# A change to a kernel

A Trainium2 kernel in raw Bass. Each change is traced through the code before it is run; then its result is given, and at the end why.

## The inputs

From the reference program:

~~~python
D_MODEL = 1024
BATCH = 1
SEQ = 1024
DEPTH = 2
CTX_LEN = 256
GRID_W = 64
HEAD_DIM = 64
ROPE_BASE = 10000.0
EPS = 1e-6
NEG_INF = -1e30
ATTN_SCALE = HEAD_DIM ** -0.5
Q_BLOCK = 128
N_EVEN = (DEPTH + 1) // 2
N_ODD = DEPTH // 2
A_HEADS = 8
A_KV_HEADS = 2
A_GROUP = A_HEADS // A_KV_HEADS
WINDOW = 128
A_WIDTH = A_HEADS * HEAD_DIM
B_HEADS = 4
B_VDIM = 2 * HEAD_DIM
B_WIDTH = B_HEADS * B_VDIM
EVEN_SPLITS = (A_WIDTH, A_KV_HEADS * HEAD_DIM, A_KV_HEADS * HEAD_DIM, A_WIDTH,
               B_HEADS * 2 * HEAD_DIM, B_HEADS * 2 * HEAD_DIM, B_WIDTH, B_WIDTH)
EVEN_IN = sum(EVEN_SPLITS)
G_HEADS = 4
G_DK = (D_MODEL // 2) // G_HEADS
G_DV = D_MODEL // G_HEADS
G_RANK = 16
G_TAU = 16.0
G_CHUNK = 64
ODD_SPLITS = (G_HEADS * G_DK, G_HEADS * G_DK, G_HEADS * G_DV, G_HEADS * G_DV, G_RANK, G_RANK)
ODD_IN = sum(ODD_SPLITS)
DEPTH_2 = 1
CHUNK = 64
N_META = 16
POOL_GROUPS = 4
POOL_WINDOWS = (2, 4, 8, 16)
POOL_WIDTH = D_MODEL // 4
CONV_WIDTH = D_MODEL // 4
def setup_inputs(seed=0):
    out = dict(first_inputs(seed))
    for name, value in second_inputs(seed + 1).items():
        if name != "x":
            out[name + "_2"] = value
    return out
def setup_inputs(seed=0):
    import zlib
    import numpy as np
    out = dict(_drawn_inputs(seed))
    spreads = {}
    factors = {'a_q_norm': 8.0,
     'a_k_norm': 8.0,
     'a_sink': 8.0,
     'b_q_norm': 4.919,
     'b_k_norm': 5.105,
     'b_lambda_q1': 44.842,
     'b_lambda_k1': 4.551,
     'b_lambda_q2': 3.817,
     'b_lambda_k2': 2.972,
     'b_subln': 3.238,
     'gla_ba_f': 3.615,
     'gla_ba_b': 3.732,
     'norm1_g_2': 3.06,
     'pool_b_2': 23.271,
     'conv_b_2': 17.583,
     'conv_ln_g_2': 17.068,
     'conv_ln_b_2': 29.606,
     'router_g_b_2': 17.62,
     'router_e_b_2': 41.978,
     'final_g_2': 8.013,
     'norm2_g_2': 6.32}
    for name, (base, spread) in spreads.items():
        noise = np.random.default_rng([zlib.crc32(name.encode()), seed]).standard_normal(out[name].shape)
        drawn = base * np.exp(spread * noise) if base else spread * noise
        out[name] = jnp.asarray(drawn.astype(out[name].dtype))
    for name, factor in factors.items():
        out[name] = (out[name] * factor).astype(out[name].dtype)
    return out
~~~

## The kernel

This version passes the check below. Parts that the changes do not touch are left out, as marked.

~~~python
from contextlib import ExitStack
import itertools
import numpy as np
import concourse.bass as bass
from concourse import mybir
F32 = mybir.dt.float32
F32R = mybir.dt.float32r
BF16 = mybir.dt.bfloat16
ALU = mybir.AluOpType
ACT = mybir.ActivationFunctionType
AX = mybir.AxisListType.X
P = 128
D = 1024
# ... lines 14 to 24 left out
SCALE = HD ** -0.5
# ... lines 26 to 30 left out
NTT = T // P
# ... lines 32 to 100 left out
ROUTE_WIDTHS = [("before", P), ("tile_end", 7), ("tile_at", 16), ("spare_off", 16), ("tile_no", 15), ("bound", NTILE + 1), ("column", P),
                ("token_hi", 2 * NTT), ("token_lo", 1), ("order", 4)]
# ... lines 103 to 123 left out
        self.eng, self.sem, self.n = eng, sem, 0
# ... lines 125 to 134 left out
    def sem(name):
        if not name.startswith("gp_"):
            mine.append(ctx.enter_context(nc.semaphore(f"{name}_{nc_tag(nc)}")))
            return mine[-1]
        return nc.alloc_semaphore(f"{name}_{nc_tag(nc)}")
# ... lines 140 to 149 left out
def load_exp_ln(nc):
    nc.scalar.preload_act_table_set("natural_log_exp_and_others")
# ... lines 152 to 163 left out
def setup_phase(nc, E, dram):
    with ExitStack() as ctx:
        sb, ps, sem = phase(nc, ctx)
# ... lines 167 to 179 left out
        load_exp_ln(nc)
# ... lines 181 to 191 left out
        def _(eng):
# ... lines 193 to 195 left out
            eng.activation(sg[:], col(E.par, PARAM_AT, "cond"), ACT.Exp, scale=-1.0).then_inc(asteps, 1)
# ... lines 197 to 202 left out
            for i in range(KD):
                if i == KD - 1:
                    eng.wait_ge(rows_done, 1)
                    eng.activation(rows[:, 0:2 * 512], rows_p[:, 0:2, :].rearrange("p b n -> p (b n)"),
                                   ACT.Copy).then_inc(rows_ready, 1)
# ... lines 208 to 283 left out
def gemm_phase(nc, E, wts, jobs, feed, adaln=None, decay_rows=None, spill=None, restore=None, sums=False, branch=None):
    with ExitStack() as ctx:
        sb, ps, sem = phase(nc, ctx)
# ... lines 287 to 306 left out
        if feed.norm is not None:
            rstd = feed.norm.sums_of
            ss_done, mean_ready, rstd_ready = sem("square_sums_done"), sem("square_mean_ready"), sem("norm_rstd_ready")
            load_exp_ln(nc)
# ... lines 311 to 358 left out
        if "rope" in kinds:
            load_exp_ln(nc)
# ... lines 361 to 381 left out
        if "decay" in kinds:
# ... lines 383 to 386 left out
            load_exp_ln(nc)
# ... lines 388 to 463 left out
        def _(eng):
            def round_w(w):
                if w >= wts.loaded:
                    eng.wait_ge(w_in[w % NSTG], 16 * (w // NSTG + 1 - (w % NSTG < wts.loaded)))
                eng.activation(whi[:, w % 2, :], stage[:, w % NSTG, :], ACT.Copy).then_inc(w_hi, 1)
# ... lines 469 to 478 left out
            def out_high(i, t, src):
# ... lines 480 to 482 left out
                eng.activation(outb[:, turn[i] % 2, 0, off:off + n].bitcast(F32R), src, ACT.Copy).then_inc(out_hi, 1)
            def roots(i):
                for t, (off, n) in enumerate(jobs[i].tiles):
# ... lines 486 to 489 left out
                    eng.activation(rs[:, 0:n], aux[0][:, 0:n], ACT.Ln, scale=1.0 / HD, bias=E.eps[:]).then_inc(ms_ready, 1)
                    eng.wait_ge(ms_ready, r + 1)
                    eng.activation(rs[:, 0:n], rs[:, 0:n], ACT.Exp, scale=-0.5).then_inc(rs_ready, 1)
# ... lines 493 to 499 left out
            def mean_root(t):
                off, n = feed.tiles[t]
                eng.wait_ge(ss_done, t + 1)
                eng.activation(rstd(off, n), acc[1][:, t, 0:n], ACT.Ln, scale=1.0 / D, bias=E.eps[:]).then_inc(mean_ready, 1)
                eng.wait_ge(mean_ready, t + 1)
                eng.activation(rstd(off, n), rstd(off, n), ACT.Exp, scale=-0.5).then_inc(rstd_ready, 1)
            def operand_high(i):
# ... lines 507 to 514 left out
                if shift is None:
                    eng.activation(dst, x, ACT.Copy).then_inc(fed_hi, 1)
# ... lines 517 to 544 left out
            for i, j in enumerate(jobs):
                if sums and i >= 1:
                    squares(i - 1)
                if adaln is not None and i == 2:
                    eng.wait_ge(cond_in, 16)
                    eng.activation(ring[:], cond[:], ACT.Exp, scale=-1.0).then_inc(cond_exp, 1)
# ... lines 551 to 558 left out
                for t, (off, n) in enumerate(j.tiles):
# ... lines 560 to 571 left out
                    elif j.kind == "pool":
# ... lines 573 to 575 left out
                        eng.activation(work[:, j.a.f, META + off:META + off + n], src, ACT.Copy).then_inc(free[i % NA], 1)
# ... lines 577 to 579 left out
                    elif j.kind == "rope":
# ... lines 581 to 586 left out
                        eng.activation(xg[:, off:off + n], src, ACT.Copy, scale=j.a.gain).then_inc(free[i % NA], 1)
# ... lines 588 to 591 left out
                    elif j.kind == "gate" and j.a.last:
                        eng.wait_ge(gated, 4 * j.a.f + 2 + t + 1)
                        eng.activation(halves(j.a.hi[:, j.a.f, off:off + n]), merged(t, n), ACT.Copy).then_inc(m_hi, 1)
# ... lines 595 to 598 left out
                if branch is not None and i == 34:
                    eng.wait_ge(var_done, 1)
                    for t in range(2):
                        ins = eng.activation(work[:, 2, XC[t]], side[t][:], ACT.Ln, scale=1.0 / 256, bias=E.eps[:])
                    ins.then_inc(mean_sq_ready, 1)
                    eng.wait_ge(mean_sq_ready, 1)
                    eng.activation(work[:, 2, META:META + T], work[:, 2, META:META + T], ACT.Exp, scale=-0.5).then_inc(root_ready, 1)
# ... lines 606 to 610 left out
                if j.kind == "decay":
# ... lines 612 to 614 left out
                    eng.activation(fa[:], fa[:], ACT.Exp, scale=-1.0).then_inc(f_act, 1)
# ... lines 616 to 1015 left out
def attention_phase(nc, E, NT, chunks, mode, inputs, restore=()):
    diff, fox, sink = mode == "diff", mode == "fox", mode == "sink"
    with ExitStack() as ctx:
        sb, ps, sem = phase(nc, ctx)
# ... lines 1020 to 1030 left out
        on = sb("o_n", [P, 4, 2, P])
# ... lines 1032 to 1036 left out
        NTB = 2 if SBK + SB1 < 6 else 1
# ... lines 1038 to 1041 left out
        (scored, maxed, exped, sinked, w_ready, t_done, pv_done, on_ready, out_ready, rows_in, steps) = (
            sem(n) for n in ("scored", "max_ready", "exp_ready", "sink_ready", "diff_ready", "transposed",
                             "pv_done", "o_n_ready", "out_ready", "gp_rows_loaded", "dve_steps"))
# ... lines 1045 to 1050 left out
        load_exp_ln(nc)
# ... lines 1052 to 1094 left out
        def _(eng):
            def load(dst, x, loaded):
                eng.dma_start(dst, x).then_inc(loaded, 16)
            for c, ch in enumerate(chunks):
# ... lines 1099 to 1105 left out
                if c >= 2:
                    eng.wait_ge(out_ready, outs_before[c - 1])
# ... lines 1108 to 1115 left out
        def _(eng):
            def gated(m):
# ... lines 1118 to 1124 left out
                eng.tensor_tensor(o, o, gate[:, c % 2, u.q0:u.q0 + n], ALU.mult).then_inc(out_ready, 1)
            def store(c):
                for m in range(outs_before[c], outs_before[c + 1]):
                    gated(m)
                eng.wait_ge(out_ready, outs_before[c + 1])
# ... lines 1130 to 1166 left out
        def _(eng):
            def copy(out, in_):
                return eng.activation(out, in_, ACT.Copy)
            def exps(i, n):
                c, u = units[i]
                for q, a in softmaxes(i)[n:n + 1]:
# ... lines 1173 to 1177 left out
                    for h in range(u.rows):
                        at = part_of(u, h)
                        ins = eng.activation(pr[:, q % 4, at], S[s_of[q]][:, at], ACT.Exp, bias=st[:, q % 4, 1, h:h + 1],
                                             scale=SCALE, accum_out=st[:, q % 4, 2, h:h + 1])
# ... lines 1182 to 1185 left out
            def root(i):
# ... lines 1187 to 1199 left out
                eng.activation(r, r, ACT.Ln, scale=1.0 / P, bias=E.eps[:]).then_inc(ms_ready, 1)
                eng.wait_ge(ms_ready, i + 1)
                eng.activation(r, r, ACT.Exp, scale=-0.5).then_inc(root_ready, 1)
            def output_copy(m):
# ... lines 1204 to 1211 left out
                eng.activation(oT[:, c % 2, u.q0:u.q0 + n], TB[g % NTB][:, 0:n], ACT.Copy,
                               scale=E.subln[:]).then_inc(copied[g % NTB], 1)
# ... lines 1214 to 1443 left out
def wide_attention_phase(nc, E, NT, units, keys, values, sink, consts, into=None, ahead=(), early={}):
    with ExitStack() as ctx:
        sb, ps, sem = phase(nc, ctx)
# ... lines 1447 to 1470 left out
        (pre_done, max_done, es_in, es_ready, rows_ready, t_done, t_copied, st_done, exped, pv_done, ln_ready, root_ready,
         o_read, out_ready, v_in, keys_set, q_set, ones_set, nsc_ready, sel_in, sel_ready, cleared, steps) = (sem(n) for n in (
             "pre_scores_done", "max_done", "sink_in", "sink_exp_ready", "rows_ready", "transposed", "transposed_copied",
             "scores_t_done", "exp_ready", "pv_done", "log_sum_ready", "recip_ready", "o_read", "out_ready",
# ... lines 1475 to 1479 left out
        load_exp_ln(nc)
# ... lines 1481 to 1524 left out
        def _(eng):
# ... lines 1526 to 1555 left out
            def load_gate(n):
                if n >= 3:
                    eng.wait_ge(out_ready, n - 2)
# ... lines 1559 to 1588 left out
        def _(eng):
# ... lines 1590 to 1596 left out
            for n, u in enumerate(units):
                eng.wait_ge(out_ready, n + 1)
# ... lines 1599 to 1603 left out
        def _(eng):
            def exps(n, b):
# ... lines 1606 to 1610 left out
                eng.activation(pT[0:w, q % 3, c0:512], ST[q % 2][0:w, c0:512], ACT.Exp, scale=SCALE).then_inc(exped, 1)
            def root(n):
# ... lines 1613 to 1619 left out
                eng.activation(r, r, ACT.Exp, scale=-1.0).then_inc(root_ready, 1)
            def output_high(n):
                u, (rows, _) = units[n], rows_of(n)
                eng.wait_ge(o_read, n + 1)
                eng.activation(halves(into[0][rows, u.out[0], u.out[1]]), fout[n % 2][rows], ACT.Copy).then_inc(o_hi, 1)
# ... lines 1625 to 1627 left out
            def copy_rows(n):
                eng.wait_ge(t_done, t_no["rows", n] + 1)
                eng.activation(q2[64:64 + R, n % QS, :], TR[0:R, :], ACT.Copy).then_inc(t_copied, 1)
# ... lines 1631 to 1650 left out
        def _(eng):
# ... lines 1652 to 1679 left out
            def output(n):
                s = n % 3
                eng.wait_ge(root_ready, n + 1)
                if fox:
                    rows, _ = rows_of(n)
                    if n >= 2:
                        eng.wait_ge(out_ready, n - 1)
# ... lines 1687 to 1695 left out
                eng.tensor_tensor(o, o, gate[:, s, :], ALU.mult).then_inc(out_ready, 1)
            def output_low(n):
# ... lines 1698 to 1700 left out
                eng.tensor_tensor(lo, fout[n % 2][rows], hi.bitcast(F32), ALU.subtract).then_inc(out_ready, 1)
# ... lines 1702 to 1855 left out
def gla_phase(nc, E, dram):
    with ExitStack() as ctx:
        sb, ps, sem = phase(nc, ctx)
# ... lines 1859 to 1888 left out
        load_exp_ln(nc)
# ... lines 1890 to 1920 left out
        def _(eng):
            chain = Chain(eng, asteps)
            def log1p(g):
# ... lines 1924 to 1928 left out
                chain(eng.activation(A, A, ACT.Exp, scale=-1.0))
                eng.activation(A, A, ACT.Ln, bias=1.0).then_inc(ln_done, 1)
            def exps(g):
                M, A, CUM = M2[:, g % 2, :], A2[:, g % 2, :], CUM2[:, g % 2, :]
                eng.wait_ge(cum_done, g + 1)
                eng.activation(dec[:, g % 4, :], bl[:, g % 4, :], ACT.Exp, scale=ISC)
                eng.activation(A[:, 0:T], CUM[:, 0:T], ACT.Exp, scale=ISC)
                chain(eng.activation(M, M, ACT.Exp, scale=ISC))
                eng.activation(CUM[:, 0:T], CUM[:, 0:T], ACT.Exp, scale=-ISC).then_inc(e_done, 1)
            def copy_group(h, i):
                eng.wait_ge(t_done, TG * h + i + 1)
                if i < NVG:
                    if i == 0 and h >= 2:
                        eng.wait_ge(o_done, NX * (h - 1))
                    ins = eng.activation(v[:, h % 2, 2 * i:2 * i + 2, :].rearrange("p b f -> p (b f)"), TR[:], ACT.Copy)
                else:
# ... lines 1945 to 1948 left out
                    ins = eng.activation(K2T[:, d, 4 * j:4 * j + nb, :].rearrange("p b f -> p (b f)"), TR[:, 0:nb * P], ACT.Copy)
                ins.then_inc(t_copied, 1)
            def out(h, p):
# ... lines 1952 to 1955 left out
                eng.activation(OX[:, h % 2, :, p * P:(p + 1) * P],
                               OPB[n % 2][:, 0:256].rearrange("p (e c) -> p e c", e=2), ACT.Copy).then_inc(o_copied, 1)
# ... lines 1958 to 1964 left out
            def root(h, t):
# ... lines 1966 to 1968 left out
                eng.activation(rs[:], Z[:, t, :], ACT.Ln, scale=1.0 / GDV, bias=E.eps[:]).then_inc(ms_ready, 1)
                eng.wait_ge(ms_ready, 2 * h + t + 1)
                eng.activation(rs[:], rs[:], ACT.Exp, scale=-0.5).then_inc(rs_done, 1)
# ... lines 1972 to 2220 left out
                        z(2 * h + 2 + n // 5)
                    for d in range(2):
                        state(h, n, d)
                att(h, 0)
                for p in range(NX):
                    if p + 1 < NX:
                        att(h, p + 1)
                    if more:
                        group(h + 1, p)
                    o(h, p)
                    if h >= 1 and p in (1, 3):
                        sum_squares(h - 1, p // 2)
                if more:
                    for i in range(NX, TG):
                        group(h + 1, i)
            for t in range(2):
                sum_squares(GH - 1, t)
def chunk_order(d, nx, nctx):
    if d == 0:
        return [nx + c for c in range(nctx)] + list(range(nx))
    return [nx + c for c in reversed(range(nctx))] + list(reversed(range(nx)))
def moe_phase(nc, E, dram):
    with ExitStack() as ctx:
        sb, ps, sem = phase(nc, ctx)
        NS, R = 5, 8
        flat = E.X[:].rearrange("p k n -> p (k n)")
        NU_ROWS = 3
        rows_of = [sb(f"token_rows{i}", [P, D])[:] for i in range(1)]
        xs = flat[:, 8 * D:10 * D].rearrange("p (t n) -> p t n", n=D)
        yt = flat[:, 0:2 * D].rearrange("p (t n) -> p t n", n=D)
        yg = flat[:, 2 * D:8 * D].rearrange("p (t r n) -> p t r n", r=2, n=D)
        ht = sb("h_tokens", [P, NTT, D])
        fgain = sb("final_rows", [P, D])
        rows_of += [fgain[:]]
        stage = sb("expert_stage", [P, NS, D])
        rows_of += [stage[:, NS - 1, :]]
        whi, wlo = sb("expert_hi", [P, R, D], F32R), sb("expert_lo", [P, R, D], F32R)
        uhi, ulo = sb("slots_hi", [P, 2, D], F32R), sb("slots_lo", [P, 2, D], F32R)
        silu_hid = sb("silu_hidden", [P, 4, EH])
        silu, hid = silu_hid[:, 0:2, :], silu_hid[:, 2:4, :]
        lgt = silu_hid[0:20, :, :].rearrange("p a n -> p (a n)")
        hhi, hlo = sb("hidden_hi", [P, 2, EH], F32R), sb("hidden_lo", [P, 2, EH], F32R)
        wr, rc = sb("router_w", [P, KD, 20]), sb("route_consts", [P, ROUTE_N])
        ss, rstd, fss, frs = (sb(n, [P, NTT]) for n in ("sum_sq", "rstd", "final_sum_sq", "final_rstd"))
        lg = sb("logits", [P, NTT, 20])
        first = sb("first", [P, NTT, 4])
        ge, sel_t, tok_at, col_hot = (
            flat[:, 2 * D + 512 * a:2 * D + 512 * b].rearrange("p (i n) -> p i n", i=2 * NTT) for a, b in ((0, 1), (1, 2), (2, 3), (3, 5)))
        sel_t, tok_at, col_hot = sel_t[:, :, 0:NTILE], tok_at.bitcast(BF16)[:, :, 0:2 * NTILE], col_hot.bitcast(BF16)
        tile_no, column = sb("slot_tile_no", [P, 2 * NTT]), sb("slot_column", [P, 2 * NTT])
        before_b, ones_b, msum_b = sb("before_b", [P, P], BF16), sb("ones_b", [P, P], BF16), sb("mask_b", [P, NTT, NE], BF16)
        inv_f, inv = sb("slot_token_f", [P, NTILE]), sb("slot_token", [P, NTILE], mybir.dt.uint32)
        s1, s2, t4, ex, gs = (sb(n, [P, NTT, 4]) for n in ("sel1", "sel2", "tmp4", "ex", "gsel"))
        m, rem, sm, gw, v1, v2 = (sb(n, [P, NTT]) for n in ("m", "rem", "sm", "gw", "v1", "v2"))
        m1, m2, slot, tmp = (sb(n, [P, NTT, NE]) for n in ("mask1", "mask2", "slot", "slot_tmp"))
        cw = sb("comb_w", [P, 2, NTT])
        cnt, over, incl, adj = (sb(n, [P, NE]) for n in ("count", "spare", "spare_sum", "spare_at"))
        cmp = sb("count_over", [P, NE, 7])
        sl = sb("slot_of", [P, 2, NTT])
        second_f, place = sb("second_choice", [P, NTILE]), sb("slot_place", [P, NTILE], mybir.dt.uint32)
        tcmp = flat[0:1, 2 * D + 2560:2 * D + 2560 + NSPARE * NE].rearrange("p (s e) -> p s e", e=NE)
        tsum, texp = sb("spare_count", [1, NSPARE]), sb("spare_expert", [1, NSPARE], mybir.dt.int32)
        TX, YP = ps("slots_t", [P, D]), ps("expert_out", [P, D])
        UP, HT = [ps(f"expert_up{i}", [P, 512]) for i in range(2)], ps("hidden_t", [P, 512])
        LG, LGT, POS, INV, CNT = HT[:, 0:NTT * 20], UP, UP[1], UP[0], HT[:, 256:256 + NE]
        TF = [TX, YP]
        wr_in, small_in, wr_ready, t_done, copied, squared, ms_ready, rs_ready, half_done, half_copied, logits_done = (
            sem(n) for n in ("router_loaded", "small_loaded", "router_ready", "transposed", "copied", "squared",
                             "mean_square_ready", "rstd_ready", "logits_t_done", "logits_t_copied", "logits_done"))
        x_in, x_out, masks_ready, pos_done, places_ready, inverse_done, inverse_ready, experts_ready, u_ready = (
            sem(n) for n in ("exp_in", "exp_out", "masks_ready", "positions_done", "places_ready", "inverse_done",
                             "inverse_ready", "experts_ready", "u_ready"))
        u_stored = [sem(f"token_rows_stored{i}") for i in range(NU_ROWS)]
        w_in = [sem(f"expert_loaded{i}") for i in range(NS)]
        w_hi, w_lo, used = sem("expert_hi_ready"), sem("expert_lo_ready"), sem("expert_used")
        u_hi, u_lo, h_t, silu_done, h_ready, h_hi, h_lo, y_ready = (sem(n) for n in (
            "slots_hi_ready", "slots_lo_ready", "hidden_t_done", "silu_done", "hidden_ready", "hidden_hi_ready",
            "hidden_lo_ready", "expert_out_ready"))
        slots_cleared, fgain_in = sem("slots_cleared"), sem("final_gain_loaded")
        xs_in, y_out = [sem(f"gp_slots_loaded{i}") for i in range(2)], [sem(f"gp_expert_stored{i}") for i in range(2)]
# ... lines 2301 to 2306 stand in the diff
        for j in range(NTILE + 1):
            if j < NTILE:
                first_up[j] = len(units)
                units += [(j, i) for i in range(4)]
            if j >= 1:
                first_down[j - 1] = len(units)
                units += [(j - 1, i) for i in (4, 5)]
        NU = len(units)
        ahead = {}
        for j in range(NTILE + 1):
            end = first_up[j + 1] if j + 1 < NTILE else first_down[NTILE - 1] if j + 1 == NTILE else NU
            start = first_up[j] if j < NTILE else first_down[NTILE - 1]
            ahead[j] = [n for n in range(start + R, end + R) if n < NU]
        def gain_of(k):
            return col(E.par, PARAM_AT, "norm2", k)
        @block.sync
        def _(eng):
            eng.dma_start(wr[:], dram["router_w"]).then_inc(wr_in, 16)
            eng.dma_start(rc[:], dram["route"]).then_inc(small_in, 16)
            expert = {}
            for n, (j, i) in enumerate(units):
                if n == NS - 1:
                    for t in range(NTT):
                        eng.wait_ge(u_ready, t + 1)
                        eng.dma_start(dram["normed"][P * t:P * t + P, :], rows_of[t % NU_ROWS]).then_inc(u_stored[t % NU_ROWS], 16)
                    for s in range(NU_ROWS):
                        eng.wait_ge(u_stored[s], 16 * ((NTT - s + NU_ROWS - 1) // NU_ROWS))
                    eng.dma_start(fgain[:], dram["final_row"].to_broadcast([P, D])).then_inc(fgain_in, 16)
                if n >= NS:
                    eng.wait_ge(w_lo, n - NS + 1)
                if j < NE:
                    src = dram["exp_w"][j][:, D * i:D * i + D]
                else:
                    if j == NE and i == 0:
                        eng.wait_ge(experts_ready, 1)
                    if i == 0:
                        expert[j] = eng.value_load(texp[0:1, j - NE:j - NE + 1], min_val=0, max_val=NE - 1)
                    src = dram["exp_w"][bass.ds(expert[j], 1)].rearrange("e p n -> p (e n)")[:, D * i:D * i + D]
                eng.dma_start(stage[:, n % NS, :], src).then_inc(w_in[n % NS], 16)
            def expert_rows(t):
                rows = dram["expert_out"][:, :].rearrange("(r t p) n -> t p r n", r=2, p=P)
                eng.dma_start(yg[:, t % 3, :, :], rows[t]).then_inc(y_in[t % 3], 16)
            eng.wait_ge(t_done, NTT + NTILE)
            for b in range(2):
                eng.wait_ge(y_out[b], 16 * ((NTILE - b + 1) // 2))
            for t in range(3):
                expert_rows(t)
            for t in range(NTT):
                if t + 3 < NTT:
# ... lines 2356 to 2361 stand in the diff
        def _(eng):
            def slots_in(j):
                if j >= 2:
                    eng.wait_ge(t_done, NTT + j - 1)
                eng.indirect_dma_start(
                    out=xs[:, j % 2, :], out_offset=None, in_=dram["normed"][:, :],
                    in_offset=bass.IndirectOffsetOnAxis(ap=inv[:, j:j + 1], axis=0),
                    bounds_check=T - 1, oob_is_err=False).then_inc(xs_in[j % 2], 16)
            def expert_out(j):
                eng.wait_ge(y_ready, j + 1)
                eng.indirect_dma_start(
                    out=dram["expert_out"][:, :], out_offset=bass.IndirectOffsetOnAxis(ap=place[:, j:j + 1], axis=0),
                    in_=yt[:, j % 2, :], in_offset=None, bounds_check=2 * T - 1, oob_is_err=False).then_inc(y_out[j % 2], 16)
            for s in range(NU_ROWS):
                eng.wait_ge(u_stored[s], 16 * ((NTT - s + NU_ROWS - 1) // NU_ROWS))
            eng.wait_ge(t_done, NTT)
            eng.wait_ge(half_done, 2)
            eng.memset(xs, 0.0).then_inc(slots_cleared, 1)
            eng.wait_ge(slots_cleared, 1)
            eng.wait_ge(inverse_ready, 1)
            slots_in(0)
            slots_in(1)
            for j in range(NTILE + 2):
                if j + 2 < NTILE:
                    slots_in(j + 2)
                if j == 2:
# ... lines 2388 to 2393 stand in the diff
                eng.wait_ge(w_in[n % NS], 16 * (n // NS + 1))
                if n >= R:
                    eng.wait_ge(used, n - R + 1)
                i = units[n][1]
                if i < 4:
                    for q in range(2):
                        c = slice(512 * q, 512 * q + 512)
                        ins = eng.activation(whi[:, n % R, c], stage[:, n % NS, c], ACT.Copy, scale=gain_of(2 * i + q))
                else:
                    ins = eng.activation(whi[:, n % R, :], stage[:, n % NS, :], ACT.Copy)
                ins.then_inc(w_hi, 1)
            def slots_hi(j):
                eng.wait_ge(t_done, NTT + j + 1)
                eng.activation(uhi[:, j % 2, :], TX[:], ACT.Copy).then_inc(u_hi, 1)
            for t in range(NTT):
                eng.wait_ge(copied, t + 1)
                if t >= 2:
                    eng.wait_ge(squared, t - 1)
                eng.activation(uhi[:, t % 2, :], ht[:, t, :], ACT.Square, accum_out=ss[:, t:t + 1]).then_inc(squared, 1)
            eng.wait_ge(squared, NTT)
            eng.activation(rstd[:], ss[:], ACT.Ln, scale=1.0 / D, bias=E.eps[:]).then_inc(ms_ready, 1)
            eng.wait_ge(ms_ready, 1)
            eng.activation(rstd[:], rstd[:], ACT.Exp, scale=-0.5).then_inc(rs_ready, 1)
            def half(h):
                eng.wait_ge(half_done, h + 1)
                eng.activation(lgt[:, 512 * h:512 * h + 512], LGT[h][0:20, :], ACT.Copy).then_inc(half_copied, 1)
            def scaled(t):
                if t >= NU_ROWS:
                    eng.wait_ge(u_stored[t % NU_ROWS], 16 * (t // NU_ROWS))
                eng.activation(rows_of[t % NU_ROWS], ht[:, t, :], ACT.Copy, scale=rstd[:, t:t + 1]).then_inc(u_ready, 1)
            eng.wait_ge(rs_ready, 1)
            round_w(0)
            half(0)
            scaled(0)
            round_w(1)
            for t in (1, 2):
                scaled(t)
            half(1)
            scaled(3)
            for n in range(2):
                eng.wait_ge(x_in, n + 1)
                eng.activation(ex[:], t4[:], ACT.Exp).then_inc(x_out, 1)
            for t in range(4, NTT):
                scaled(t)
            for n in range(2, R):
                round_w(n)
            slots_hi(0)
            for j in range(NTILE + 2):
                if j >= 2:
                    eng.wait_ge(used, first_down[j - 2] + 2)
                    if j >= 4:
                        eng.wait_ge(y_out[j % 2], 16 * ((j - 2) // 2))
                    eng.activation(yt[:, j % 2, :], YP[:], ACT.Copy).then_inc(y_ready, 1)
                for n in ahead.get(j, [])[0:3]:
                    round_w(n)
                if 1 <= j <= NTILE:
                    eng.wait_ge(h_t, j)
                    eng.activation(hhi[:, (j - 1) % 2, :], HT[:, 0:EH], ACT.Copy).then_inc(h_hi, 1)
                if j < NTILE:
                    eng.wait_ge(used, first_up[j] + 4)
                    if j >= 2:
                        eng.wait_ge(h_ready, j - 1)
                    eng.activation(silu[:, j % 2, :], UP[j % 2][:, 0:EH], ACT.Silu).then_inc(silu_done, 1)
                for n in ahead.get(j, [])[3:4]:
                    round_w(n)
                if j + 1 < NTILE:
# ... lines 2460 to 2465 stand in the diff
                eng.wait_ge(f_sq, t + 1)
                eng.activation(frs[:, t:t + 1], fss[:, t:t + 1], ACT.Ln, scale=1.0 / D, bias=E.eps[:]).then_inc(f_ms, 1)
                eng.wait_ge(f_ms, t + 1)
                eng.activation(frs[:, t:t + 1], frs[:, t:t + 1], ACT.Exp, scale=-0.5).then_inc(f_rs, 1)
        @block.vector
        def _(eng):
            chain = Chain(eng, steps)
            def split_w(n):
                eng.wait_ge(w_hi, n + 1)
                i = units[n][1]
                if i < 4:
                    for q in range(2):
                        c = slice(512 * q, 512 * q + 512)
                        ins = eng.scalar_tensor_tensor(wlo[:, n % R, c], stage[:, n % NS, c], gain_of(2 * i + q),
                                                       whi[:, n % R, c].bitcast(F32), ALU.mult, ALU.subtract)
                else:
                    ins = eng.tensor_tensor(wlo[:, n % R, :], stage[:, n % NS, :], whi[:, n % R, :].bitcast(F32), ALU.subtract)
                ins.then_inc(w_lo, 1)
            def slots_lo(j):
                eng.wait_ge(u_hi, j + 1)
                eng.tensor_tensor(ulo[:, j % 2, :], TX[:], uhi[:, j % 2, :].bitcast(F32), ALU.subtract).then_inc(u_lo, 1)
            def b4(x):
                return x[:].unsqueeze(2).to_broadcast([P, NTT, 4])
            def first_max(sel, val, src):
                order = col(rc, ROUTE_AT, "order").unsqueeze(1).to_broadcast([P, NTT, 4])
                chain(eng.tensor_reduce(val[:], src, AX, ALU.max))
                chain(eng.tensor_tensor(sel[:], src, b4(val), ALU.is_ge))
                chain(eng.tensor_tensor(first[:], sel[:], order, ALU.mult))
                chain(eng.tensor_reduce(rem[:], first[:], AX, ALU.max))
                chain(eng.tensor_tensor(sel[:], first[:], b4(rem), ALU.is_equal))
            for t in range(NTT):
                eng.wait_ge(t_done, t + 1)
                eng.tensor_copy(ht[:, t, :], TF[t % 2][:]).then_inc(copied, 1)
                if t == 0:
                    eng.wait_ge(wr_in, 16)
                    eng.tensor_tensor(wr[:], wr[:], col(E.par, PARAM_AT, "norm2").unsqueeze(2).to_broadcast([P, KD, 20]),
                                      ALU.mult).then_inc(wr_ready, 1)
            for n in range(2):
                split_w(n)
            eng.wait_ge(small_in, 16)
            chain(eng.tensor_copy(before_b[:], col(rc, ROUTE_AT, "before")))
            chain(eng.tensor_copy(ones_b[:], col(E.con, CONST_AT, "ones")))
            eng.wait_ge(rs_ready, 1)
            eng.wait_ge(logits_done, 2)
            chain(eng.tensor_tensor(lg[:], LG.rearrange("p (t n) -> p t n", n=20),
                                    rstd[:].unsqueeze(2).to_broadcast([P, NTT, 20]), ALU.mult))
            chain(eng.tensor_tensor(lg[:], lg[:], col(E.par, PARAM_AT, "rbias").unsqueeze(1).to_broadcast([P, NTT, 20]), ALU.add))
            g = lg[:, :, 0:4]
            first_max(gs, m, g)
            chain(eng.tensor_tensor(t4[:], g, b4(m), ALU.subtract))
            eng.engine_nop().then_inc(x_in, 1)
            eng.wait_ge(x_out, 1)
            chain(eng.tensor_reduce(gw[:], ex[:], AX, ALU.add))
            chain(eng.reciprocal(gw[:], gw[:]))
            e4 = lg[:, :, 4:20].rearrange("p t (g j) -> p t g j", g=4)
            picked = tmp[:].rearrange("p t (g j) -> p t g j", g=4)
            chain(eng.tensor_tensor(picked, e4, gs[:].unsqueeze(3).to_broadcast([P, NTT, 4, 4]), ALU.mult))
            chain(eng.tensor_reduce(s2[:], tmp[:].rearrange("p t (g j) -> p t j g", g=4), AX, ALU.add))
            chain(eng.tensor_reduce(m[:], s2[:], AX, ALU.max))
            chain(eng.tensor_tensor(t4[:], s2[:], b4(m), ALU.subtract))
            eng.engine_nop().then_inc(x_in, 1)
            eng.wait_ge(x_out, 2)
            chain(eng.tensor_reduce(sm[:], ex[:], AX, ALU.add))
            chain(eng.reciprocal(sm[:], sm[:]))
            chain(eng.tensor_tensor(ex[:], ex[:], b4(sm), ALU.mult))
            first_max(s1, v1, ex[:])
            chain(eng.scalar_tensor_tensor(t4[:], s1[:], -2.0, ex[:], ALU.mult, ALU.add))
            first_max(s2, v2, t4[:])
            for sel, mask in ((s1, m1), (s2, m2)):
                chain(eng.tensor_tensor(mask[:].rearrange("p t (g j) -> p t g j", g=4),
                                        gs[:].unsqueeze(3).to_broadcast([P, NTT, 4, 4]),
                                        sel[:].unsqueeze(2).to_broadcast([P, NTT, 4, 4]), ALU.mult))
            eng.tensor_tensor(msum_b[:], m1[:], m2[:], ALU.add).then_inc(masks_ready, 1)
            chain(eng.tensor_tensor(sm[:], v1[:], v2[:], ALU.add))
            chain(eng.reciprocal(sm[:], sm[:]))
            chain(eng.tensor_tensor(sm[:], sm[:], gw[:], ALU.mult))
            chain(eng.tensor_tensor(cw[:, 0, :], v1[:], sm[:], ALU.mult))
            chain(eng.tensor_tensor(cw[:, 1, :], v2[:], sm[:], ALU.mult))
            eng.wait_ge(pos_done, 1)
            chain(eng.tensor_copy(cnt[:], CNT))
            chain(eng.tensor_tensor(cmp[:], cnt[:].unsqueeze(2).to_broadcast([P, NE, 7]),
                                    col(rc, ROUTE_AT, "tile_end").unsqueeze(1).to_broadcast([P, NE, 7]), ALU.is_gt))
            chain(eng.tensor_reduce(over[:], cmp[:], AX, ALU.add))
            chain(eng.tensor_tensor_scan(incl[:], col(E.con, CONST_AT, "ones", 0, NE), over[:], 0.0, ALU.mult, ALU.add))
            chain(eng.tensor_tensor(adj[:], incl[:], over[:], ALU.subtract))
            chain(eng.scalar_tensor_tensor(adj[:], adj[:], float(P), col(rc, ROUTE_AT, "spare_off"), ALU.mult, ALU.add))
            pos = POS[:, 0:NTT * NE].rearrange("p (t e) -> p t e", e=NE)
            chain(eng.tensor_scalar(tmp[:], pos, float(P), None, ALU.is_ge))
            chain(eng.tensor_tensor(tmp[:], tmp[:], adj[:].unsqueeze(1).to_broadcast([P, NTT, NE]), ALU.mult))
            chain(eng.tensor_tensor(tmp[:], pos, tmp[:], ALU.add))
            chain(eng.tensor_tensor(slot[:], tmp[:], col(rc, ROUTE_AT, "tile_at").unsqueeze(1).to_broadcast([P, NTT, NE]), ALU.add))
            for r, mask in enumerate((m1, m2)):
                chain(eng.tensor_tensor(tmp[:], slot[:], mask[:], ALU.mult))
                chain(eng.tensor_reduce(sl[:, r, :], tmp[:], AX, ALU.add))
            def wide(x, n):
                return x.unsqueeze(2).to_broadcast([P, 2 * NTT, n])
            at = sl[:].rearrange("p r t -> p (r t)")
            chain(eng.tensor_tensor(ge, wide(at, NTILE + 1),
                                    col(rc, ROUTE_AT, "bound").unsqueeze(1).to_broadcast([P, 2 * NTT, NTILE + 1]), ALU.is_ge))
            chain(eng.tensor_reduce(tile_no[:], ge, AX, ALU.add))
            chain(eng.tensor_scalar(tile_no[:], tile_no[:], -float(P), float(P), ALU.mult, ALU.add))
            chain(eng.tensor_tensor(column[:], at, tile_no[:], ALU.add))
            eng.tensor_tensor(col_hot, wide(column[:], P), col(rc, ROUTE_AT, "column").unsqueeze(1).to_broadcast([P, 2 * NTT, P]),
                              ALU.is_equal).then_inc(places_ready, 1)
            chain(eng.tensor_tensor(sel_t, ge[:, :, 0:NTILE], ge[:, :, 1:NTILE + 1], ALU.subtract))
            eng.tensor_tensor(tok_at[:, :, 0:NTILE], sel_t, wide(col(rc, ROUTE_AT, "token_hi"), NTILE), ALU.mult).then_inc(places_ready, 1)
            eng.tensor_scalar(tok_at[:, :, NTILE:], sel_t, col(rc, ROUTE_AT, "token_lo"), None, ALU.mult).then_inc(places_ready, 1)
            split_w(2)
            eng.wait_ge(inverse_done, 1)
            chain(eng.tensor_scalar(inv_f[:], INV[:, NTILE:2 * NTILE], -1.0, float(PLACE_END), ALU.mult, ALU.add))
            chain(eng.scalar_tensor_tensor(inv_f[:], INV[:, 0:NTILE], -float(P), inv_f[:], ALU.mult, ALU.add))
            chain(eng.tensor_scalar(second_f[:], inv_f[:], float(T), -float(T), ALU.is_ge, ALU.mult))
            eng.tensor_tensor(inv[:], inv_f[:], second_f[:], ALU.add).then_inc(inverse_ready, 1)
            eng.tensor_copy(place[:], inv_f[:]).then_inc(inverse_ready, 1)
            chain(eng.tensor_tensor(tcmp, col(rc, ROUTE_AT, "tile_no")[0:1, :].unsqueeze(2).to_broadcast([1, NSPARE, NE]),
                                    incl[0:1, :].unsqueeze(1).to_broadcast([1, NSPARE, NE]), ALU.is_ge))
            chain(eng.tensor_reduce(tsum[:], tcmp, AX, ALU.add))
            eng.tensor_scalar(texp[:], tsum[:], float(NE - 1), None, ALU.min).then_inc(experts_ready, 1)
            for n in range(3, R):
                split_w(n)
            slots_lo(0)
            for j in range(NTILE + 1):
                for n in ahead[j][0:3]:
                    split_w(n)
                if j >= 1:
                    eng.wait_ge(h_hi, j)
                    eng.tensor_tensor(hlo[:, (j - 1) % 2, :], HT[:, 0:EH], hhi[:, (j - 1) % 2, :].bitcast(F32),
                                      ALU.subtract).then_inc(h_lo, 1)
                if j < NTILE:
                    eng.wait_ge(silu_done, j + 1)
                    eng.tensor_tensor(hid[:, j % 2, :], UP[j % 2][:, EH:2 * EH], silu[:, j % 2, :], ALU.mult).then_inc(h_ready, 1)
                for n in ahead[j][3:4]:
                    split_w(n)
                if j + 1 < NTILE:
                    slots_lo(j + 1)
                for n in ahead[j][4:]:
                    split_w(n)
            def combine(t):
                eng.wait_ge(y_in[t % 3], 16 * (t // 3 + 1))
                chain(eng.scalar_tensor_tensor(ht[:, t, :], yg[:, t % 3, 0, :], cw[:, 0, t:t + 1], ht[:, t, :], ALU.mult, ALU.add))
                eng.scalar_tensor_tensor(ht[:, t, :], yg[:, t % 3, 1, :], cw[:, 1, t:t + 1], ht[:, t, :],
                                         ALU.mult, ALU.add).then_inc(comb_done, 1)
            combine(0)
            eng.wait_ge(fgain_in, 16)
            for t in range(NTT):
# ... lines 2611 to 2617 stand in the diff
            def tokens_t(t):
                if t >= 2:
                    eng.wait_ge(copied, t - 1)
                for k in range(KD):
                    mm = eng.transpose(TF[t % 2][:, P * k:P * k + P], E.X[:, k, X0 + P * t:X0 + P * t + P], ident)
                mm.then_inc(t_done, 1)
            def logits_t(h, k):
                mm = eng.matmul(LGT[h][0:20, :], wr[:, k, :], E.X[:, k, X0 + 512 * h:X0 + 512 * h + 512],
                                start=k == 0, stop=k == KD - 1)
                if k == KD - 1:
                    mm.then_inc(half_done, 1)
            def logits(h):
                eng.wait_ge(half_copied, h + 1)
                for t in range(4 * h, 4 * h + 4):
                    mm = eng.transpose(LG[:, 20 * t:20 * t + 20], lgt[:, P * t:P * t + P], ident[0:20, 0:20])
                mm.then_inc(logits_done, 1)
            tokens_t(0)
            tokens_t(1)
            eng.wait_ge(wr_ready, 1)
            for k in range(KD):
                logits_t(0, k)
                if k + 2 < NTT:
                    tokens_t(k + 2)
            for k in range(KD):
                logits_t(1, k)
                if k == 2:
                    logits(0)
            logits(1)
            eng.wait_ge(masks_ready, 1)
            rows = msum_b[:].rearrange("p t e -> p (t e)")
            for t in range(NTT):
                eng.matmul(CNT, ones_b[:], rows[:, NE * t:NE * t + NE], start=t == 0, stop=t == NTT - 1)
            for s in range(NTT):
                mm = eng.matmul(POS[:, NE * s:NE * NTT], before_b[:] if s == 0 else ones_b[:], rows[:, 0:NE * (NTT - s)],
                                start=s == 0, stop=s == NTT - 1, skip_group_check=True)
            mm.then_inc(pos_done, 1)
            eng.wait_ge(places_ready, 3)
            for i in range(2 * NTT):
                mm = eng.matmul(INV[:, 0:2 * NTILE], col_hot[:, i, :], tok_at[:, i, :], start=i == 0, stop=i == 2 * NTT - 1)
            mm.then_inc(inverse_done, 1)
            def slots_t(j):
                eng.wait_ge(xs_in[j % 2], 16 * (j // 2 + 1))
                if j >= 1:
                    eng.wait_ge(u_lo, j)
                for k in range(KD):
                    mm = eng.transpose(TX[:, P * k:P * k + P], xs[:, j % 2, P * k:P * k + P], ident)
                mm.then_inc(t_done, 1)
            def up(j, i):
                n = first_up[j] + i
                eng.wait_ge(w_lo, n + 1)
                for q in range(2):
                    k = 2 * i + q
                    uh, ul = (u[:, j % 2, P * k:P * k + P] for u in (uhi, ulo))
                    wh, wl = (w[:, n % R, 512 * q:512 * q + 512] for w in (whi, wlo))
                    eng.matmul(UP[j % 2][:], uh, wh, start=k == 0, stop=False)
                    eng.matmul(UP[j % 2][:], uh, wl, start=False, stop=False)
                    mm = eng.matmul(UP[j % 2][:], ul, wh, start=False, stop=k == KD - 1)
                mm.then_inc(used, 1)
            def down(j, c):
                n = first_down[j] + c
                eng.wait_ge(w_lo, n + 1)
                uh, ul = (u[:, j % 2, P * c:P * c + P] for u in (hhi, hlo))
                for lhs, w, first, last in ((uh, whi, c == 0, False), (uh, wlo, False, False), (ul, whi, False, c == 1)):
                    for q in range(2):
                        mm = eng.matmul(YP[:, 512 * q:512 * q + 512], lhs, w[:, n % R, 512 * q:512 * q + 512],
                                        start=first, stop=last)
                mm.then_inc(used, 1)
            slots_t(0)
            for j in range(NTILE + 1):
                if j < NTILE:
                    eng.wait_ge(u_lo, j + 1)
                    if j >= 2:
                        eng.wait_ge(h_ready, j - 1)
                    for i in range(3):
                        up(j, i)
                if j >= 1:
                    eng.wait_ge(h_ready, j)
                    if j >= 2:
                        eng.wait_ge(h_lo, j - 1)
                    for c in range(2):
# ... lines 2698 to 2709 left out
def build(nc, d):
    TAGS.update(n=0, used=[])
    with ExitStack() as ctx:
# ... lines 2713 to 2756 left out
        with ExitStack() as c:
# ... lines 2758 to 2761 left out
            for f in range(26):
# ... lines 2763 to 2766 left out
                elif f == 5 or 18 <= f < 22: kind[f] = ("store", dict(func=ACT.Copy))
# ... lines 2768 to 2810 left out
        with ExitStack() as c:
# ... lines 2812 to 2816 left out
            for f in range(25):
                jobs.append(Job(f, 0, KD, (hi, lo, 0), XT if f < 4 or 16 <= f < 24 else TILES1, "store",
                                func=ACT.Silu if 16 <= f < 24 else ACT.Copy, out=P2[f]))
# ... lines 2820 to 2825 left out
        with ExitStack() as c:
# ... lines 2827 to 2835 left out
            for n, f in enumerate(order):
# ... lines 2837 to 2842 left out
                if 2 <= f < 6:
                    kind, func = ("conv_v", ACT.Copy) if f < 4 else ("conv_g", ACT.Sigmoid)
# ... lines 2845 to 2850 left out
                func = ACT.Sigmoid if f >= 19 else ACT.Copy
# ... lines 2852 to 2972 left out
~~~

## The check

Each version is built for the chip and then run in the instruction-level simulator with its race detector on. The run must end, and the outputs must be finite and agree with the reference within bounds. A version can fail by a data race, a semaphore race, a deadlock, NaN or inf, wrong values, a read of memory that it has not written, or a refusal by the build. The simulator fills memory that was never written with NaN and refuses most reads of bytes that still belong to an earlier tile.

## Change 1, to the kernel above

~~~diff
--- before.py
+++ after.py
@@ -2301,6 +2301,7 @@
         y_in = [sem(f"expert_rows_loaded{i}") for i in range(3)]
         comb_done, f_sq, f_ms, f_rs, out_ready, steps = (sem(n) for n in (
             "combined", "final_squared", "final_mean", "final_rstd_ready", "out_ready", "dve_steps"))
+        TD, out_right = 640, sem("out_right_ready")
         load_exp_ln(nc)
         block = ctx.enter_context(nc.Block())
         units, first_up, first_down = [], {}, {}
@@ -2356,6 +2357,7 @@
                     eng.wait_ge(comb_done, t + 1)
                     expert_rows(t + 3)
                 eng.wait_ge(out_ready, t + 1)
+                eng.wait_ge(out_right, t + 1)
                 eng.dma_start(dram["y"][P * t:P * t + P, :], ht[:, t, :]).then_inc(E.y_stored, 16)
             eng.wait_ge(E.y_stored, 16 * NTT)
         @block.gpsimd
@@ -2388,6 +2390,11 @@
                     eng.wait_ge(inverse_ready, 2)
                 if j >= 2:
                     expert_out(j - 2)
+            eng.wait_ge(fgain_in, 16)
+            for t in range(NTT):
+                eng.wait_ge(f_rs, t + 1)
+                eng.scalar_tensor_tensor(ht[:, t, TD:], ht[:, t, TD:], frs[:, t:t + 1], fgain[:, TD:],
+                                         ALU.mult, ALU.mult).then_inc(out_right, 1)
         @block.scalar
         def _(eng):
             def round_w(n):
@@ -2460,6 +2467,7 @@
                     slots_hi(j + 1)
                 for n in ahead.get(j, [])[4:]:
                     round_w(n)
+            load_exp_ln(nc)
             for t in range(NTT):
                 eng.wait_ge(comb_done, t + 1)
                 eng.activation(stage[:, 0, :], ht[:, t, :], ACT.Square, accum_out=fss[:, t:t + 1]).then_inc(f_sq, 1)
@@ -2611,7 +2619,8 @@
                 if t + 1 < NTT:
                     combine(t + 1)
                 eng.wait_ge(f_rs, t + 1)
-                eng.scalar_tensor_tensor(ht[:, t, :], ht[:, t, :], frs[:, t:t + 1], fgain[:], ALU.mult, ALU.mult).then_inc(out_ready, 1)
+                eng.scalar_tensor_tensor(ht[:, t, 0:TD], ht[:, t, 0:TD], frs[:, t:t + 1], fgain[:, 0:TD],
+                                         ALU.mult, ALU.mult).then_inc(out_ready, 1)
         @block.tensor
         def _(eng):
             ident, ones = (col(E.con, CONST_AT, n) for n in ("ident", "ones"))
~~~

### Trace

1. The diff, hunk by hunk.
 - Hunk 1 adds `TD = 640` and the semaphore `out_right`.
 - Hunk 2 adds `eng.wait_ge(out_right, t + 1)` on sync before the `y` store.
 - Hunk 3 adds a gpsimd tail: a wait on `fgain_in`, then per t a wait on `f_rs` and a `scalar_tensor_tensor` on `ht[:, t, 640:]`.
 - Hunk 4 adds `load_exp_ln(nc)` on scalar before the final loop.
 - Hunk 5 narrows vector's final multiply to columns 0:640.

2. Hunk 1. `sem("out_right_ready")` does not start with `gp_`, so it joins `mine` and lives until the phase's context exits. The name differs from `"out_ready"`. Only gpsimd increments it, and only sync waits on it. D is 1024, so the right part is 384 columns and the left 640. Their sum is 1024, with no gap or overlap. No SBUF or PSUM space is added.

3. Hunk 2. Does the store see both parts? For t=0 sync waits `out_ready` 1 and `out_right` 1. For t=4 it waits 5 and 5. For t=7 it waits 8 and 8. Each semaphore has one incrementing engine, one increment per t, issued in t order. Since T is 1024, NTT is 8 and the totals are 8 each. The increments are attached to the multiplies, so each signals its own completed write. The eight values are reachable, and no other increment can meet them.

4. Hunk 3, the input `ht`. Could gpsimd write before combine(t) finishes, or while scalar squares the same row? Combine's second multiply-add increments `comb_done`; scalar waits `comb_done >= t+1`, runs Square over all of `ht[:, t, :]` and increments `f_sq`. Scalar then waits `f_sq >= t+1`, runs Ln, waits `f_ms`, and runs Exp with `.then_inc(f_rs, 1)`. For t=0, `f_rs >= 1` therefore follows combine(0) and the Square. For t=5 and t=7 the thresholds 6 and 8 follow likewise. Both the read-after-write and the write-after-read are covered by that chain.

5. Is `frs[:, t:t+1]` or `fgain` still changing? Exp for t is what raises `f_rs` to t+1; later scalar passes touch only columns from t+1 on. `fgain` also serves as `rows_of[1]`. Sync waits every `u_stored[s]` before loading the gain, and gpsimd waits `fgain_in >= 16`, the full increment of that one DMA. The gain is in place for both readers.

6. Do vector and gpsimd collide? For one t, vector writes bytes 0..2559 of the row and gpsimd bytes 2560..4095. Vector's combine(t+1) works on another row, also disjoint. Reads of `frs` and `fgain` are shared reads only. Consecutive gpsimd instructions use different t, so the Trainium skill's GPSIMD warning about cores running apart finds no produced-and-consumed pair. The VectorE/GpSimd shared port only costs time, per the skill's SBUF page.

7. Is the instruction legal on gpsimd? All operands are float32 in SBUF starting at partition 0: `ht`, `fgain`, and the `[P, 1]` scalar `frs`. No PSUM is touched, which is the barrier that the engine has. The skill does not say whether the GPSIMD engine takes this particular two-operation form. That remains a small build risk.

8. Can the new gpsimd waits make a cycle? The tail follows the loop to j=NTILE+1, whose last act is `expert_out(NTILE-1)`. All `y_out` increments are thus issued before gpsimd waits on `fgain_in`. Sync's `expert_rows(0..2)`, combine(0), and scalar's first `f_rs` need nothing from `out_right`. Inside sync's loop, `expert_rows(t+3)` is issued before the wait for `out_right`; at t=0 it waits only `comb_done` 1. Combine(3) needs that load, and the right part of row 0 needs only `f_rs` 1. Progress continues through t=7.

9. Hunk 4. The last activations before the load include Silu; after it come Square, Ln and Exp. `natural_log_exp_and_others` holds exp and ln; Square is not spelled out there. The helper selects the scalar engine, and it stands after the last `round_w`, so no Silu follows on the wrong set. It adds no memory operand or semaphore. Placing it inside the scalar block affects scalar's stream only.

10. Hunk 5. `fgain[:, 0:TD]` and `ht[:, t, 0:TD]` both have 640 columns. `out_ready` still rises once per t. The vector's waits for `fgain_in` and `f_rs` remain.

11. Weighing: the riskiest access is gpsimd's in-place write of `ht[:, t, TD:]`; `eng.wait_ge(f_rs, t + 1)` orders it, and `out_right` orders the store after it. Values are the same product split by columns. The residual doubt is builder acceptance of the gpsimd form. The forecast is a pass.

Verdict before the run: it passes the check (chance of passing: 83 in 100).

### Result

The version was refused by the build.

~~~text
ValueError: I-24540: Engine Pool is invalid for TensorScalarPtr instruction. Must be DVE. A scalar_tensor_tensor runs only on the Vector engine (DVE), and the compiler refuses the program. Use nc.vector.scalar_tensor_tensor
  line 2978, in kernel: build(nc, d)
  line 2901, in build: moe_phase(nc, E, dict(router_w=d["router_w"], route=d["route"], norm2_row=d["norm2_row"], final_row=d["final_row"], exp_w=d["exp_w"],
  line 2363, in moe_phase: @block.gpsimd
  line 2396, in _: eng.scalar_tensor_tensor(ht[:, t, TD:], ht[:, t, TD:], frs[:, t:t + 1], fgain[:, TD:],
~~~

## Trying a fix

The build refuses the Pool engine as the issuer of TensorScalarPtr, naming `scalar_tensor_tensor` as a form for the Vector engine only. The last traceback entry, line 2396, is the multiply that the change added to the gpsimd tail: `ht[:, t, TD:]` times `frs[:, t:t + 1]` times `fgain[:, TD:]`. Step 7 left this form open as a build risk. The other printed `scalar_tensor_tensor` calls stand in the vector block. The repair can form the same product on gpsimd from accepted instructions. Two `tensor_tensor` multiplies do so, with `frs` broadcast over the 384 columns. The second reads what the first wrote, so it needs a semaphore wait; only the second may raise `out_right`. Moving the work back to vector would undo the change.

~~~diff
--- before.py
+++ after.py
@@ -2302,5 +2302,5 @@
         comb_done, f_sq, f_ms, f_rs, out_ready, steps = (sem(n) for n in (
             "combined", "final_squared", "final_mean", "final_rstd_ready", "out_ready", "dve_steps"))
-        TD, out_right = 640, sem("out_right_ready")
+        TD, out_right, right_scaled = 640, sem("out_right_ready"), sem("right_scaled")
         load_exp_ln(nc)
         block = ctx.enter_context(nc.Block())
@@ -2394,6 +2394,8 @@
             for t in range(NTT):
                 eng.wait_ge(f_rs, t + 1)
-                eng.scalar_tensor_tensor(ht[:, t, TD:], ht[:, t, TD:], frs[:, t:t + 1], fgain[:, TD:],
-                                         ALU.mult, ALU.mult).then_inc(out_right, 1)
+                eng.tensor_tensor(ht[:, t, TD:], ht[:, t, TD:], frs[:, t:t + 1].to_broadcast([P, D - TD]),
+                                  ALU.mult).then_inc(right_scaled, 1)
+                eng.wait_ge(right_scaled, t + 1)
+                eng.tensor_tensor(ht[:, t, TD:], ht[:, t, TD:], fgain[:, TD:], ALU.mult).then_inc(out_right, 1)
         @block.scalar
         def _(eng):
~~~

No TensorScalarPtr remains on Pool, and both products keep their order. `right_scaled` reaches t + 1 before the gain multiply reads the row, and `out_right` still rises eight times. The patch adds one semaphore and no memory. Left to doubt are the two-dimensional broadcast of `frs`, and the table load after Silu, which the refusal came too early to test. Both look sound, so a pass is likely. Chance of passing: 88 in 100.

The patched version passed the check.

The run confirms that gpsimd takes two `tensor_tensor` multiplies, one of them with `frs` broadcast, in place of the fused form; the patched version was not run on a chip. The patch cures the fault for the check and keeps the 640/384 split. It gives up the single fused instruction for two, with a semaphore wait between them. Scalar could have done the scaling by `frs` instead. The table load passed only together with the rest.

## Why change 1 failed

The rule that decides the case comes from the build message: a `scalar_tensor_tensor` must be issued by the Vector engine. Before the change every printed one was, the final multiply over all of `ht[:, t, :]` included, and that protected these columns. The Trainium skill's GPSIMD page names `tensor_tensor` as an operation of that engine, and the run shows it accepted here.

On a chip. The build refuses this version, so no program exists and nothing reaches a chip.

The trace in hindsight. Step 7 went wrong. It asked whether the instruction is legal on gpsimd, answered from dtype, start partition and "No PSUM is touched, which is the barrier that the engine has", and left the operation itself as "a small build risk". That PSUM is the only barrier was assumed without checking.

The printed code gave a warning before the run: every other `scalar_tensor_tensor` in the printed lines of `moe_phase` stands in `@block.vector`, while its printed gpsimd block before the change issues, apart from waits, only a `memset` and indirect DMAs. That is not a proof, but it should have outweighed the clean ordering found in steps 3 to 6 and 8, which could not decide a refusal of the engine.

Step 11 then took the in-place write for the riskiest access, reduced the open question to "residual doubt" and forecast a pass. The patched version kept the waits on `fgain_in` and `f_rs` and the guard `out_right`, and no second fault showed.

To carry over. When a change moves an instruction to another engine, settle first whether that engine accepts that very operation, apart from its memory, dtype and ordering; a `scalar_tensor_tensor` is refused on gpsimd, while plain `tensor_tensor` multiplies on the same columns are shown here to pass.
